# A change to a kernel

A Trainium2 kernel in Tile. Each change is traced through the code before it is run; then its result is given, and at the end why.

## The inputs

From the reference program:

~~~python
D_MODEL = 1024
BATCH = 1
SEQ = 512
DEPTH = 2
CHUNK = 64
D_MIX = D_MODEL
A_WIDTH = D_MIX // 4
A_HEADS = 4
A_HEAD_DIM = A_WIDTH // A_HEADS
A_BLOCK = 128
POOL_WINDOWS = (2, 4, 8, 16)
B_WIDTH = D_MIX // 4
B_GROUP_DIM = B_WIDTH // len(POOL_WINDOWS)
C_WIDTH = D_MIX - A_WIDTH - B_WIDTH
C_HEADS = 8
C_HEAD_DIM = C_WIDTH // C_HEADS
ROPE_BASE = 10000.0
IN_COLS = 2 * A_WIDTH + B_WIDTH + 4 * C_WIDTH
D_FF = ((8 * D_MODEL // 3 + 127) // 128) * 128
CONV_WIDTH = 3
EPS = 1e-6
kernel_name = "hybrid_gmlp_pool_retention_convffn"
_drawn_inputs = setup_inputs
def setup_inputs(seed: int = 0) -> dict:
    key = jax.random.key(seed)
    ks = jax.random.split(key, 20)
    f32 = jnp.float32
    nrm = lambda k, shape, s: jax.random.normal(k, shape, f32) * s
    return {
        "x": jax.random.normal(ks[0], (BATCH, SEQ, D_MODEL), f32),
        "norm1_g": 1.0 + nrm(ks[1], (DEPTH, D_MODEL), 0.05),
        "w_in": nrm(ks[2], (DEPTH, D_MODEL, IN_COLS), D_MODEL ** -0.5),
        "a_vnorm_g": 1.0 + nrm(ks[3], (DEPTH, A_WIDTH), 0.05),
        "a_ws": nrm(ks[4], (DEPTH, A_HEADS, A_BLOCK, A_BLOCK), 0.5 * A_BLOCK ** -0.5),
        "a_bs": 1.0 + nrm(ks[5], (DEPTH, A_HEADS, A_BLOCK), 0.1),
        "b_w": nrm(ks[6], (DEPTH, len(POOL_WINDOWS), B_GROUP_DIM, B_GROUP_DIM), B_GROUP_DIM ** -0.5),
        "b_scale": 1.0 + nrm(ks[7], (DEPTH, B_WIDTH), 0.1),
        "c_norm_g": 1.0 + nrm(ks[8], (DEPTH, C_WIDTH), 0.05),
        "w_out": nrm(ks[9], (DEPTH, D_MIX, D_MODEL), D_MIX ** -0.5),
        "norm2_g": 1.0 + nrm(ks[10], (DEPTH, D_MODEL), 0.05),
        "w_up": nrm(ks[11], (DEPTH, D_MODEL, 2 * D_FF), D_MODEL ** -0.5),
        "conv_w": nrm(ks[12], (DEPTH, CONV_WIDTH, 2 * D_FF), CONV_WIDTH ** -0.5),
        "conv_b": nrm(ks[13], (DEPTH, 2 * D_FF), 0.02),
        "w_down": nrm(ks[14], (DEPTH, D_FF, D_MODEL), D_FF ** -0.5),
        "final_g": 1.0 + nrm(ks[15], (D_MODEL,), 0.05),
    }
def setup_inputs(seed=0):
    import zlib
    import numpy as np
    out = dict(_drawn_inputs(seed))
    spreads = {}
    factors = {'a_vnorm_g': 6.905, 'conv_b': 3.031, 'c_norm_g': 2.773}
    for name, (base, spread) in spreads.items():
        noise = np.random.default_rng([zlib.crc32(name.encode()), seed]).standard_normal(out[name].shape)
        drawn = base * np.exp(spread * noise) if base else spread * noise
        out[name] = __import__('jax').numpy.asarray(drawn.astype(out[name].dtype))
    for name, factor in factors.items():
        out[name] = (out[name] * factor).astype(out[name].dtype)
    return out
~~~

## The kernel

This version passes the check below.

~~~python
from contextlib import ExitStack
import numpy as np
import concourse.bass as bass
import concourse.tile as tile
from concourse import mybir
from concourse._compat import with_exitstack
from concourse.masks import make_identity
F32 = mybir.dt.float32
F32R = mybir.dt.float32r
AF = mybir.ActivationFunctionType
ALU = mybir.AluOpType
AX = mybir.AxisListType
P = 128
D = 1024
T = 512
DEPTH = 2
KT = D // P
NT = T // P
AW = 256
CW = 512
HEADS = 8
DH = 64
CHUNK = 64
DFF = 2816
FT = DFF // P
NHALF = 2
FH = FT // NHALF
WINS = (2, 4, 8, 16)
EPS = 1e-6
C_N1, C_N2, C_VG, C_BS, C_CG, C_CW, C_CB = 0, 8, 16, 18, 20, 24, 24 + 3 * 2 * FT
LC = C_CB + 2 * FT
C_FG = DEPTH * LC
NV = C_FG + KT
SLOTS_PER_LAYER = 96
LOOK = 3
class Weights:
    def __init__(self, tc, ctx, wflat):
        self.nc = tc.nc
        self.w = wflat
        self.raw_pool = ctx.enter_context(tc.tile_pool(name="wraw", bufs=5))
        self.hi_pool = ctx.enter_context(tc.tile_pool(name="whi", bufs=LOOK + 2))
        self.lo_pool = ctx.enter_context(tc.tile_pool(name="wlo", bufs=LOOK + 2))
        self.n = DEPTH * SLOTS_PER_LAYER
        self.next = 0
        self.slots = {}
    def first(self, load_x):
        nc = self.nc
        for s in range(4):
            raw = self.raw_pool.tile([P, 2, T], F32, tag="raw", name=f"wr{s}")
            hi = self.hi_pool.tile([P, 2, T], F32R, tag="hi", name=f"wh{s}")
            lo = self.lo_pool.tile([P, 2, T], F32R, tag="lo", name=f"wl{s}")
            for i in range(2):
                r = raw[:, i]
                nc.sync.dma_start(out=r, in_=self.w[s, :, i * T : (i + 1) * T])
                load_x(2 * s + i)
                nc.scalar.copy(hi[:, i], r)
                nc.vector.tensor_tensor(out=lo[:, i], in0=r, in1=hi[:, i].bitcast(F32), op=ALU.subtract)
            self.slots[s] = tuple(t.rearrange("p a (b c) -> p (a b) c", c=P) for t in (hi, lo))
        self.next = 4
    def _emit(self, s):
        nc = self.nc
        src = self.raw_pool.tile([P, KT, P], F32, tag="raw", name=f"wr{s}")
        nc.sync.dma_start(out=src, in_=self.w[s].rearrange("p (k c) -> p k c", k=KT))
        hi = self.hi_pool.tile([P, KT, P], F32R, tag="hi", name=f"wh{s}")
        lo = self.lo_pool.tile([P, KT, P], F32R, tag="lo", name=f"wl{s}")
        nc.scalar.copy(hi, src)
        nc.vector.tensor_tensor(out=lo, in0=src, in1=hi.bitcast(F32), op=ALU.subtract)
        self.slots[s] = (hi, lo)
        self.slots.pop(s - LOOK - 2, None)
    def get(self, s):
        while self.next < min(self.n, s + LOOK + 1):
            self._emit(self.next)
            self.next += 1
        return self.slots[s]
@with_exitstack
def trunk(ctx: ExitStack, tc: tile.TileContext, xT, wflat, vec, ws_t, bias_t, bw, rope, dmask, cnt, sel, out):
    nc = tc.nc
    cp = ctx.enter_context(tc.tile_pool(name="const", bufs=1))
    lp = ctx.enter_context(tc.tile_pool(name="layer", bufs=1))
    up = ctx.enter_context(tc.tile_pool(name="units", bufs=45))
    pp = ctx.enter_context(tc.tile_pool(name="padded", bufs=4))
    sp = ctx.enter_context(tc.tile_pool(name="small", bufs=4))
    qsp = ctx.enter_context(tc.tile_pool(name="qs", bufs=4))
    psp = ctx.enter_context(tc.tile_pool(name="ps", bufs=8, space=bass.MemoryType.PSUM))
    W = Weights(tc, ctx, wflat)
    def U(name, dt=F32, cols=T):
        return up.tile([P, cols], dt, tag="u", name=name)
    def PS(name):
        return psp.tile([P, T], F32, tag="ps", name=name)
    def f(ap):
        return ap.bitcast(F32)
    def split(src, name, cols=T):
        hi = U(name + "h", F32R, cols)
        lo = U(name + "l", F32R, cols)
        nc.scalar.copy(hi, src)
        nc.vector.tensor_tensor(out=lo, in0=src, in1=f(hi), op=ALU.subtract)
        return hi, lo
    X = []
    vecs = cp.tile([P, NV], F32, name="vecs")
    ident = cp.tile([P, P], F32, name="ident")
    make_identity(nc, ident)
    ones = cp.tile([P, 1], F32, name="ones")
    nc.vector.memset(ones, 1.0)
    eps = cp.tile([P, 1], F32, name="eps")
    nc.vector.memset(eps, EPS)
    selt = cp.tile([P, 2], F32, name="selt")
    nc.gpsimd.dma_start(out=selt, in_=sel)
    cntt = cp.tile([P, 2, 17], F32, name="cntt")
    nc.gpsimd.dma_start(out=cntt, in_=cnt)
    dmp = ctx.enter_context(tc.tile_pool(name="dm", bufs=3))
    def rsqrt(src, n, scale, name):
        m = sp.tile([P, n], F32, tag="rm", name=name + "m")
        nc.vector.tensor_scalar(out=m, in0=src, scalar1=-0.5 * scale, scalar2=-0.5 * EPS, op0=ALU.mult, op1=ALU.add)
        r0 = sp.tile([P, n], F32, tag="r0", name=name + "a")
        nc.scalar.activation(out=r0, in_=src, func=AF.Sqrt, scale=scale, bias=eps)
        nc.vector.reciprocal(r0, r0)
        nc.vector.tensor_tensor(out=m, in0=m, in1=r0, op=ALU.mult)
        nc.vector.tensor_tensor(out=m, in0=m, in1=r0, op=ALU.mult)
        r = sp.tile([P, n], F32, tag="rr", name=name + "r")
        nc.vector.scalar_tensor_tensor(out=r, in0=m, scalar=1.5, in1=r0, op0=ALU.add, op1=ALU.mult)
        return r
    class Norm:
        def __init__(self, name, col):
            self.name, self.col = name, col
            self.h, self.l = [], []
            self.s = None
        def feed(self, k, parts=True):
            n = f"{self.name}_{k}"
            if parts:
                g = vecs[:, self.col + k : self.col + k + 1]
                hi = U(n + "h", F32R)
                lo = U(n + "l", F32R)
                nc.scalar.activation(out=hi, in_=X[k], func=AF.Identity, scale=g)
                nc.vector.scalar_tensor_tensor(out=lo, in0=X[k], scalar=g, in1=f(hi), op0=ALU.mult, op1=ALU.subtract)
                self.h.append(hi)
                self.l.append(lo)
            sq = U(n + "q")
            nc.scalar.activation(out=sq, in_=X[k], func=AF.Square)
            if k == 0:
                self.s = sq
            elif k == KT - 1:
                self.last = sq
            else:
                nc.vector.tensor_tensor(out=self.s, in0=self.s, in1=sq, op=ALU.add)
        def stats(self):
            n = self.name
            ss = PS(n + "ss")
            for b in range(NT):
                bs = slice(b * P, (b + 1) * P)
                nc.tensor.matmul(ss[:, b : b + 1], self.s[:, bs], ones, start=True, stop=False)
                nc.tensor.matmul(ss[:, b : b + 1], self.last[:, bs], ones, start=False, stop=True)
            self.tok = rsqrt(ss[:, :NT], NT, 1.0 / D, n)
        def spread(self, copy=True):
            n = self.name
            rb = PS(n + "rb")
            for b in range(NT):
                nc.tensor.matmul(
                    rb[:, b * P : (b + 1) * P],
                    self.tok[:, b : b + 1].to_broadcast([P, P]),
                    ident,
                    start=True,
                    stop=True,
                )
            self.bc = rb
            if copy:
                self.bc = U(n + "bc")
                nc.scalar.copy(self.bc, rb)
    def mm3(ps, wt, k, xh, xl, first, last):
        hi, lo = wt
        nc.tensor.matmul(ps, hi[:, k, :], xh, start=first, stop=False)
        nc.tensor.matmul(ps, hi[:, k, :], xl, start=False, stop=False)
        nc.tensor.matmul(ps, lo[:, k, :], xh, start=False, stop=last)
    def proj(name, s, hs, ls, order=range(KT)):
        wt = W.get(s)
        ps = PS(name)
        order = list(order)
        for i, k in enumerate(order):
            mm3(ps, wt, k, hs[k], ls[k], i == 0, i == KT - 1)
        return ps
    def token_proj(name, s0, nslots, ncols, hs, ls):
        per = D // ncols
        pack = T // ncols
        full = [PS(f"{name}{b}") for b in range(NT // pack)]
        banks = [full[b // pack][:, (b % pack) * ncols : (b % pack + 1) * ncols] for b in range(NT)]
        for i in range(nslots):
            hi, lo = W.get(s0 + i)
            hi = hi.rearrange("p k c -> p (k c)").rearrange("p (k c) -> p k c", c=ncols)
            lo = lo.rearrange("p k c -> p (k c)").rearrange("p (k c) -> p k c", c=ncols)
            for kk in range(per):
                k = i * per + kk
                for b in range(NT):
                    o = banks[b]
                    bs = slice(b * P, (b + 1) * P)
                    nc.tensor.matmul(o, hs[k][:, bs], hi[:, kk, :], start=k == 0 and b % pack == 0, stop=False)
                    nc.tensor.matmul(o, hs[k][:, bs], lo[:, kk, :], start=False, stop=False)
                    nc.tensor.matmul(o, ls[k][:, bs], hi[:, kk, :], start=False, stop=k == KT - 1 and b % pack == pack - 1)
        return banks
    def mixing(l, nm, nxt):
        base = l * SLOTS_PER_LAYER
        vc = l * LC
        hs, ls = nm.h, nm.l
        def col(c):
            return vecs[:, vc + c : vc + c + 1]
        wst = lp.tile([P, 4, P], F32, tag="wst", name=f"wst{l}")
        nc.gpsimd.dma_start(out=wst, in_=ws_t[l])
        nc.gpsimd.memset(wst[CHUNK:P, :, 0:CHUNK], 0.0)
        bit = lp.tile([P, 2, P], F32, tag="bit", name=f"bit{l}")
        nc.gpsimd.dma_start(out=bit, in_=bias_t[l])
        bwt = lp.tile([P, 2, P], F32, tag="bwt", name=f"bwt{l}")
        nc.gpsimd.dma_start(out=bwt, in_=bw[l])
        cosr, sinr = U(f"cos{l}"), U(f"sin{l}")
        nc.gpsimd.dma_start(out=cosr, in_=rope[0])
        nc.gpsimd.dma_start(out=sinr, in_=rope[1])
        vb = token_proj(f"v{l}_", base, 4, CW, hs, ls)
        nm.stats()
        V = []
        def v_begin():
            for b in range(NT):
                vf = U(f"vf{l}_{b}")
                nc.scalar.activation(out=vf, in_=vb[b], func=AF.Identity, scale=nm.tok[:, b : b + 1])
                V.append(vf)
        def v_center(bs):
            mus = []
            for b in bs:
                mu = sp.tile([P, HEADS], F32, tag="mu", name=f"mu{l}_{b}")
                mus.append(mu)
                nc.vector.reduce_sum(mu, V[b].rearrange("p (h e) -> p h e", h=HEADS), axis=AX.X)
            for b, mu in zip(bs, mus):
                nc.vector.tensor_scalar(out=mu, in0=mu, scalar1=1.0 / DH, scalar2=None, op0=ALU.mult)
            for b, mu in zip(bs, mus):
                v3 = V[b].rearrange("p (h e) -> p h e", h=HEADS)
                nc.vector.tensor_tensor(
                    out=v3, in0=v3, in1=mu.unsqueeze(2).to_broadcast([P, HEADS, DH]), op=ALU.subtract
                )
            for b in bs:
                V[b] = split(V[b], f"V{l}_{b}")
        def rotated(name, ps):
            t, w = U(name + "t"), U(name + "w")
            nc.vector.tensor_tensor(out=t, in0=ps, in1=cosr, op=ALU.mult)
            for i in range(4):
                j = i ^ 1
                nc.scalar.copy(w[32 * i : 32 * i + 32], ps[32 * j : 32 * j + 32])
            nc.vector.tensor_tensor(out=w, in0=w, in1=sinr, op=ALU.mult)
            nc.vector.tensor_tensor(out=t, in0=t, in1=w, op=ALU.add)
            return t
        halves = (slice(0, DH), slice(DH, P))
        QS = {}
        def q(p):
            ps = proj(f"q{l}_{p}", base + 4 + 3 * p, hs, ls)
            if p == 0:
                nm.spread()
                nc.vector.tensor_tensor(out=cosr, in0=cosr, in1=nm.bc, op=ALU.mult)
                nc.vector.tensor_tensor(out=sinr, in0=sinr, in1=nm.bc, op=ALU.mult)
                v_begin()
            t = rotated(f"rq{l}_{p}", ps)
            qs = [qsp.tile([P, 2, T], F32R, tag="qs", name=f"qs{l}_{p}_{o}") for o in range(2)]
            for o in range(2):
                a, b = halves[o], halves[1 - o]
                nc.scalar.copy(qs[o][a, 0], t[a])
                nc.vector.tensor_tensor(out=qs[o][a, 1], in0=t[a], in1=f(qs[o])[a, 0], op=ALU.subtract)
                nc.gpsimd.dma_start(out=f(qs[o])[b], in_=f(qs[o])[a])
            QS[p] = qs
        def k(p):
            qs = QS.pop(p)
            t = rotated(f"rk{l}_{p}", proj(f"k{l}_{p}", base + 5 + 3 * p, hs, ls))
            for o in range(2):
                a, b = halves[o], halves[1 - o]
                ks = U(f"ks{l}_{p}_{o}", F32R)
                nc.scalar.copy(ks[a], t[a])
                nc.vector.tensor_tensor(out=ks[b], in0=t[a], in1=f(ks)[a], op=ALU.subtract)
                stacks[2 * p + o] = qs[o], ks
        stacks = {}
        S = {}
        y_sb = {}
        yn = {}
        def scores(h):
            qs, ks = stacks.pop(h)
            dmt = dmp.tile([P, P + T], F32, tag="dm", name=f"dm{l}_{h}")
            nc.sync.dma_start(out=dmt, in_=dmask[h])
            res = []
            for i, blocks in enumerate((((0, 0, 512, 0),), ((1, 128, 384, 0),), ((3, 256, 256, 0), (2, 256, 256, 256)))):
                ps = PS(f"sc{l}_{h}_{i}")
                n = 0
                for j, t0, w, o in blocks:
                    js = slice(j * P, (j + 1) * P)
                    nc.tensor.matmul(ps[:, o : o + w], ks[:, js], qs[:, 0, t0 : t0 + w], start=True, stop=False)
                    nc.tensor.matmul(ps[:, o : o + w], ks[:, js], qs[:, 1, t0 : t0 + w], start=False, stop=True)
                    n = o + w
                sf = U(f"sf{l}_{h}_{i}", F32, n)
                if i < 2:
                    nc.vector.tensor_tensor(out=sf, in0=ps[:, :n], in1=dmt[:, P : P + n], op=ALU.mult)
                else:
                    nc.vector.tensor_tensor(
                        out=sf.rearrange("p (a t) -> p a t", a=2),
                        in0=ps.rearrange("p (a t) -> p a t", a=2),
                        in1=bass.AP(tensor=dmt.tensor, offset=dmt.offset, ap=[dmt.ap[0], [P, 2], [1, 256]]),
                        op=ALU.mult,
                    )
                res.append(split(sf, f"S{l}_{h}_{i}", n))
            S[h] = res
        def ymix(h):
            s = S.pop(h)
            ps = PS(f"y{l}_{h}")
            todo = ((0, 0, 0, 512, 0), (1, 1, 128, 384, 0), (2, 2, 256, 256, 256), (3, 2, 256, 256, 0))
            cs = slice(h * DH, (h + 1) * DH)
            for j, i, t0, w, o in todo:
                sh, sl = s[i]
                vh, vl = V[j]
                dst = ps[:DH, t0 : t0 + w]
                nc.tensor.matmul(dst, vh[:, cs], sh[:, o : o + w], start=j == 0, stop=False)
                nc.tensor.matmul(dst, vh[:, cs], sl[:, o : o + w], start=False, stop=False)
                nc.tensor.matmul(dst, vl[:, cs], sh[:, o : o + w], start=False, stop=j == 3)
            p, odd = divmod(h, 2)
            if not odd:
                y_sb[p] = U(f"ysb{l}_{p}")
            nc.scalar.copy(y_sb[p][odd * DH : odd * DH + DH], ps[:DH])
            if odd:
                ysq[p] = U(f"ysq{l}_{p}")
                nc.scalar.activation(out=ysq[p], in_=y_sb[p], func=AF.Square)
        ysq = {}
        yr = {}
        def yvar(p):
            sq = ysq.pop(p)
            vps = PS(f"yv{l}_{p}")
            for b in range(NT):
                nc.tensor.matmul(vps[:, 2 * b : 2 * b + 2], sq[:, b * P : (b + 1) * P], selt, start=True, stop=True)
            yr[p] = rsqrt(vps[:, : 2 * NT], 2 * NT, 1.0 / DH, f"yr{l}_{p}")
        def ycat(p):
            r = yr.pop(p)
            rb = PS(f"yb{l}_{p}")
            for b in range(NT):
                for o in range(2):
                    nc.tensor.matmul(
                        rb[o * DH : o * DH + DH, b * P : (b + 1) * P],
                        r[:, 2 * b + o : 2 * b + o + 1].to_broadcast([P, DH]),
                        ident,
                        start=True,
                        stop=True,
                    )
            y = y_sb.pop(p)
            nc.vector.scalar_tensor_tensor(out=y, in0=y, scalar=col(C_CG + p), in1=rb, op0=ALU.mult, op1=ALU.mult)
            g = yn.pop(p)
            nc.vector.tensor_tensor(out=g, in0=g, in1=y, op=ALU.mult)
            cat[4 + p] = split(g, f"c{l}_{4 + p}")
        cat = [None] * KT
        def gate(p):
            ps = proj(f"g{l}_{p}", base + 6 + 3 * p, hs, ls)
            g = U(f"gs{l}_{p}")
            nc.vector.tensor_tensor(out=g, in0=ps, in1=nm.bc, op=ALU.mult)
            nc.scalar.activation(out=g, in_=g, func=AF.Silu)
            yn[p] = g
        def pool(i):
            ps = proj(f"xb{l}_{i}", base + 18 + i, hs, ls)
            PAD = 16
            def padded(n):
                t = pp.tile([P, PAD + T], F32, tag="pad", name=f"{n}{l}_{i}")
                nc.gpsimd.memset(t[:, :PAD], 0.0)
                return t
            xb = padded("xbp")
            nc.vector.tensor_tensor(out=xb[:, PAD:], in0=ps, in1=nm.bc, op=ALU.mult)
            pooled = U(f"pl{l}_{i}")
            cur, win = xb, 1
            while win < WINS[2 * i + 1]:
                nxt_s = padded(f"s{win}_")
                a, b = cur[:, PAD:], cur[:, PAD - win : PAD + T - win]
                if 2 * win < WINS[2 * i + 1]:
                    nc.vector.tensor_tensor(out=nxt_s[:, PAD:], in0=a, in1=b, op=ALU.add)
                else:
                    nc.vector.scalar_tensor_tensor(
                        out=nxt_s[:, PAD:], in0=b, scalar=selt[:, 1:2], in1=a, op0=ALU.mult, op1=ALU.add
                    )
                cur, win = nxt_s, 2 * win
            nc.vector.scalar_tensor_tensor(
                out=pooled, in0=cur[:, PAD:], scalar=cntt[:, i, 16:17], in1=xb[:, PAD:], op0=ALU.mult, op1=ALU.subtract
            )
            edge = sp.tile([P, 16], F32, tag="edge", name=f"edge{l}_{i}")
            nc.vector.tensor_tensor(out=edge, in0=cur[:, PAD : PAD + 16], in1=cntt[:, i, :16], op=ALU.mult)
            nc.vector.tensor_tensor(out=pooled[:, :16], in0=edge, in1=xb[:, PAD : PAD + 16], op=ALU.subtract)
            return pooled
        def poolmap(i, pooled):
            mp = PS(f"bm{l}_{i}")
            nc.tensor.matmul(mp, bwt[:, i, :], pooled, start=True, stop=True)
            yb = U(f"yb{l}_{i}")
            nc.scalar.activation(out=yb, in_=mp, func=AF.Identity, scale=col(C_BS + i))
            cat[2 + i] = split(yb, f"c{l}_{2 + i}")
        def va_begin():
            ab = token_proj(f"va{l}_", base + 16, 2, AW, hs, ls)
            sv = sp.tile([P, NT], F32, tag="sv", name=f"sv{l}")
            va = []
            for b in range(NT):
                v = U(f"va{l}_{b}", F32, AW)
                nc.scalar.activation(out=v, in_=ab[b], func=AF.Gelu_apprx_tanh, scale=nm.tok[:, b : b + 1])
                junk = U(f"vj{l}_{b}", F32, AW)
                nc.scalar.activation(out=junk, in_=v, func=AF.Square, accum_out=sv[:, b : b + 1])
                va.append(v)
            rv = rsqrt(sv, NT, 1.0 / AW, f"rv{l}")
            for b in range(NT):
                nc.vector.tensor_scalar(out=va[b], in0=va[b], scalar1=rv[:, b : b + 1], scalar2=None, op0=ALU.mult)
            return va
        def spatial(va):
            gp = [PS(f"sg{l}_{i}") for i in range(2)]
            for b in range(NT):
                for h in range(4):
                    nc.tensor.matmul(
                        gp[h // 2][(h % 2) * DH : (h % 2) * DH + DH, b * P : (b + 1) * P],
                        va[b][:, h * DH : (h + 1) * DH],
                        wst[:, h, :],
                        start=True,
                        stop=True,
                    )
            res = []
            for i in range(2):
                o = U(f"sgo{l}_{i}")
                nc.vector.scalar_tensor_tensor(
                    out=o.rearrange("p (b t) -> p b t", b=NT),
                    in0=gp[i].rearrange("p (b t) -> p b t", b=NT),
                    scalar=col(C_VG + i),
                    in1=bit[:, i, :].unsqueeze(1).to_broadcast([P, NT, P]),
                    op0=ALU.mult,
                    op1=ALU.add,
                )
                res.append(o)
            return res
        def acat(i, o):
            ps = proj(f"u{l}_{i}", base + 20 + i, hs, ls)
            u = U(f"us{l}_{i}")
            nc.vector.tensor_tensor(out=u, in0=ps, in1=nm.bc, op=ALU.mult)
            nc.scalar.activation(out=u, in_=u, func=AF.Gelu_apprx_tanh)
            nc.vector.tensor_tensor(out=u, in0=u, in1=o, op=ALU.mult)
            cat[i] = split(u, f"c{l}_{i}")
        q(0)
        k(0)
        gate(0)
        v_center((0, 1))
        q(1)
        scores(0)
        v_center((2, 3))
        k(1)
        scores(1)
        gate(1)
        ymix(0)
        q(2)
        scores(2)
        ymix(1)
        k(2)
        scores(3)
        gate(2)
        yvar(0)
        ymix(2)
        q(3)
        scores(4)
        ymix(3)
        ycat(0)
        k(3)
        scores(5)
        gate(3)
        yvar(1)
        ymix(4)
        va = va_begin()
        scores(6)
        ymix(5)
        ycat(1)
        p0 = pool(0)
        scores(7)
        ymix(6)
        yvar(2)
        p1 = pool(1)
        ymix(7)
        ycat(2)
        sg = spatial(va)
        acat(0, sg[0])
        poolmap(0, p0)
        yvar(3)
        acat(1, sg[1])
        poolmap(1, p1)
        ycat(3)
        ch, cl = [c[0] for c in cat], [c[1] for c in cat]
        order = (4, 5, 6, 2, 0, 1, 3, 7)
        banks = {}
        def oproj(m, a, b):
            if m not in banks:
                banks[m] = PS(f"o{l}_{m}")
            wt = W.get(base + 22 + m)
            for i in range(a, b):
                k = order[i]
                mm3(banks[m], wt, k, ch[k], cl[k], i == 0, i == KT - 1)
        oproj(0, 0, KT - 2)
        oproj(1, 0, KT - 2)
        for m in range(KT):
            oproj(m, KT - 2 if m < 2 else 0, KT)
            ps = banks[m]
            nc.vector.tensor_tensor(out=X[m], in0=X[m], in1=ps, op=ALU.add)
            nxt.feed(m)
    def ffn(l, nm, nxt, parts):
        base = l * SLOTS_PER_LAYER + 30
        vc = l * LC
        hs, ls = nm.h, nm.l
        s = base
        up_ps = [proj(f"up{l}_0_0", s, hs, ls)]
        nm.stats()
        up_ps.append(proj(f"up{l}_0_1", s + 1, hs, ls))
        nm.spread()
        for hf in range(NHALF):
            G = []
            for j in range(hf * FH, hf * FH + FH):
                c2 = []
                for which in range(2):
                    n = f"{l}_{j}_{which}"
                    ps = up_ps.pop(0) if up_ps else proj("up" + n, s, hs, ls)
                    s += 1
                    t = which * FT + j
                    w = [vecs[:, vc + C_CW + i * 2 * FT + t : vc + C_CW + i * 2 * FT + t + 1] for i in range(3)]
                    u = U("uu" + n)
                    nc.vector.tensor_tensor(out=u, in0=ps, in1=nm.bc, op=ALU.mult)
                    c = U("cc" + n)
                    nc.scalar.activation(
                        out=c, in_=u, func=AF.Identity, scale=w[2], bias=vecs[:, vc + C_CB + t : vc + C_CB + t + 1]
                    )
                    for d in (1, 2):
                        nc.vector.scalar_tensor_tensor(
                            out=c[:, d:], in0=u[:, : T - d], scalar=w[2 - d], in1=c[:, d:], op0=ALU.mult, op1=ALU.add
                        )
                    if which == 0:
                        nc.scalar.activation(out=c, in_=c, func=AF.Silu)
                    c2.append(c)
                nc.vector.tensor_tensor(out=c2[0], in0=c2[0], in1=c2[1], op=ALU.mult)
                G.append(split(c2[0], f"G{l}_{j}"))
            if hf == NHALF - 1:
                warm = sp.tile([P, 1], F32, tag="warm", name=f"warm{l}")
                nc.scalar.activation(out=warm, in_=eps, func=AF.Sqrt)
            for m in range(KT):
                ps = PS(f"dn{l}_{hf}_{m}")
                for k in range(FH):
                    i = m * FH + k
                    mm3(ps, W.get(s + i // KT), i % KT, G[k][0], G[k][1], k == 0, k == FH - 1)
                nc.vector.tensor_tensor(out=X[m], in0=X[m], in1=ps, op=ALU.add)
                if hf == NHALF - 1:
                    nxt.feed(m, parts)
            s += FH
    nm = Norm("n1_0", C_N1)
    nc.scalar.dma_start(out=vecs, in_=vec)
    def load_x(k):
        xt = cp.tile([P, T], F32, name=f"x{k}")
        nc.sync.dma_start(out=xt, in_=xT[k])
        X.append(xt)
        nm.feed(k)
    W.first(load_x)
    for l in range(DEPTH):
        n2 = Norm(f"n2_{l}", l * LC + C_N2)
        mixing(l, nm, n2)
        last = l == DEPTH - 1
        nm = Norm(f"n1_{l + 1}", C_FG if last else (l + 1) * LC + C_N1)
        ffn(l, n2, nm, not last)
    xg = []
    for k in range(2):
        xg.append(U(f"xg{k}"))
        nc.scalar.activation(out=xg[k], in_=X[k], func=AF.Identity, scale=vecs[:, C_FG + k : C_FG + k + 1])
    nm.stats()
    nm.spread(copy=False)
    rb = nm.bc
    bc = U("fbc")
    nc.scalar.copy(bc, rb)
    for k in reversed(range(KT)):
        o = U(f"fin{k}")
        if k < 2:
            nc.gpsimd.tensor_tensor(out=o, in0=xg[k], in1=bc, op=ALU.mult)
        else:
            nc.vector.scalar_tensor_tensor(
                out=o, in0=X[k], scalar=vecs[:, C_FG + k : C_FG + k + 1], in1=rb, op0=ALU.mult, op1=ALU.mult
            )
        nc.sync.dma_start(out=out[k], in_=o)
def _tables():
    f = np.float32
    half = DH // 2
    inv = f(10000.0) ** (-np.arange(half, dtype=f) / f(half))
    ang = (np.arange(T, dtype=f)[:, None] * inv[None, :]).astype(f)
    c, s = np.cos(ang).T, np.sin(ang).T
    rope = np.stack([np.tile(c, (4, 1)), np.tile(np.concatenate([-s, s]), (2, 1))]).astype(f)
    lg = np.log1p(-np.exp2(-5.0 - np.arange(HEADS, dtype=np.float64)))
    s = np.arange(P)[:, None]
    t = np.arange(T)[None, :]
    ok = (s // CHUNK) <= (t // CHUNK)
    dm = np.where(ok[None], np.exp(lg[:, None, None] * np.abs(t - s)[None]) * DH**-0.5, 0.0)
    dmask = np.concatenate([np.zeros((HEADS, P, P)), dm], axis=2).astype(f)
    cnt = np.zeros((P, 2, 17), f)
    for i in range(2):
        for p in range(P):
            w = WINS[2 * i + p // DH]
            cnt[p, i, :16] = 1.0 / np.minimum(np.arange(16) + 1, w)
            cnt[p, i, 16] = 1.0 / w
    sel = np.zeros((P, 2), f)
    sel[:DH, 0] = 1.0
    sel[DH:, 1] = 1.0
    return rope, dmask, cnt, sel
def _pack_weights(w_in, w_out, w_up, w_down):
    slots = []
    def cols(w, idx):
        n = len(idx)
        return w[:, idx].reshape(-1, P, n).transpose(1, 0, 2)
    r = np.arange
    for l in range(DEPTH):
        w = w_in[l]
        v = cols(w, 1792 + r(CW))
        slots += [v[:, 2 * i : 2 * i + 2].reshape(P, D) for i in range(4)]
        for p in range(4):
            slots += [cols(w, b + p * P + r(P)).reshape(P, D) for b in (768, 1280, 2304)]
        va = cols(w, AW + r(AW))
        slots += [va[:, 4 * i : 4 * i + 4].reshape(P, D) for i in range(2)]
        slots += [cols(w, 512 + p * P + r(P)).reshape(P, D) for p in range(2)]
        slots += [cols(w, p * P + r(P)).reshape(P, D) for p in range(2)]
        slots += [cols(w_out[l], m * P + r(P)).reshape(P, D) for m in range(KT)]
        for hf in range(NHALF):
            for j in range(hf * FH, hf * FH + FH):
                slots += [cols(w_up[l], which * DFF + j * P + r(P)).reshape(P, D) for which in range(2)]
            d = w_down[l][hf * FH * P : (hf + 1) * FH * P]
            d = d.reshape(FH, P, KT, P).transpose(1, 2, 0, 3).reshape(P, FH, D)
            slots += [d[:, i] for i in range(FH)]
    return np.stack(slots)
def kernel(**inputs):
    import concourse.bacc as _bacc
    from concourse.bass_utils import run_bass_kernel_spmd as _run
    a = {k: np.asarray(v) for k, v in inputs.items()}
    def c(v):
        return v.reshape(-1, P).T
    vec = []
    for l in range(DEPTH):
        vec += [c(a["norm1_g"][l]), c(a["norm2_g"][l]), c(a["a_vnorm_g"][l]), c(a["b_scale"][l]), c(a["c_norm_g"][l])]
        vec += [c(a["conv_w"][l, i]) for i in range(3)] + [c(a["conv_b"][l])]
    vec.append(c(a["final_g"]))
    rope, dmask, cnt, sel = _tables()
    bias_t = np.repeat(a["a_bs"].reshape(DEPTH, 2, 2, 1, P), DH, axis=3).reshape(DEPTH, 2, P, P).transpose(0, 2, 1, 3)
    bw = np.zeros((DEPTH, P, 2, P), a["b_w"].dtype)
    for g in range(4):
        o = (g % 2) * DH
        bw[:, o : o + DH, g // 2, o : o + DH] = a["b_w"][:, g]
    arrays = {
        "xT": a["x"][0].T.reshape(KT, P, T),
        "wflat": _pack_weights(a["w_in"], a["w_out"], a["w_up"], a["w_down"]),
        "vec": np.concatenate(vec, axis=1),
        "ws_t": a["a_ws"].transpose(0, 3, 1, 2),
        "bias_t": bias_t,
        "bw": bw,
        "rope": rope,
        "dmask": dmask,
        "cnt": cnt,
        "sel": sel,
    }
    nc = _bacc.Bacc("TRN2", target_bir_lowering=False, num_devices=1)
    feed, args = {}, []
    for name, v in arrays.items():
        v = np.ascontiguousarray(v)
        feed[f"in_{name}_dram"] = v
        args.append(nc.dram_tensor(f"in_{name}_dram", v.shape, mybir.dt.from_np(v.dtype), kind="ExternalInput").ap())
    args.append(nc.dram_tensor("out_0_dram", (KT, P, T), F32, kind="ExternalOutput").ap())
    with tile.TileContext(nc) as tc:
        trunk(tc, *args)
    r = _run(nc, [feed], core_ids=[0])
    y = r.results[0]["out_0_dram"]
    return np.ascontiguousarray(y.reshape(D, T).T)[None]
~~~

## The check

Each version is built for the chip and then run in the instruction-level simulator with its race detector on. The run must end, and the outputs must be finite and agree with the reference within bounds. A version can fail by a data race, a semaphore race, a deadlock, NaN or inf, wrong values, a read of memory that it has not written, or a refusal by the build. The simulator fills memory that was never written with NaN and refuses most reads of bytes that still belong to an earlier tile. Tile gives a tile its slot at its first write; tiles of one tag take their slots in the order in which the code first writes them, while other ready work may be reordered; a deadlock over slots is found when the kernel is built.

## Change 1, to the kernel above

~~~diff
--- before.py
+++ after.py
@@ -33,6 +33,15 @@
 NV = C_FG + KT
 SLOTS_PER_LAYER = 96
 LOOK = 3
+MIX = (
+    "Q0 K0 G0 v01 Q1 s0 v23 K1 s1 G1 y0 Q2 s2 y1 K2 s3 B0 y2 Q3 s4 y3 K3 s5 y4 r01 A s6 y5 m0 c0 G2 s7 y6 c1 G3 y7 B1 "
+    "a U0 r23 U1 m1 c2 c3"
+).split()
+WIDE = {"A": 2}
+SLOT = {}
+for _n in MIX:
+    if _n[0] in "QKGBUA":
+        SLOT[_n] = 4 + sum(WIDE.get(m, 1) for m in SLOT)
 class Weights:
     def __init__(self, tc, ctx, wflat):
         self.nc = tc.nc
@@ -73,11 +82,11 @@
             self.next += 1
         return self.slots[s]
 @with_exitstack
-def trunk(ctx: ExitStack, tc: tile.TileContext, xT, wflat, vec, ws_t, bias_t, bw, rope, dmask, cnt, sel, out):
+def trunk(ctx: ExitStack, tc: tile.TileContext, xT, wflat, vec, ws_t, bias_t, bw, rope, dmask, vdec, geps, cnt, sel, out):
     nc = tc.nc
     cp = ctx.enter_context(tc.tile_pool(name="const", bufs=1))
     lp = ctx.enter_context(tc.tile_pool(name="layer", bufs=1))
-    up = ctx.enter_context(tc.tile_pool(name="units", bufs=45))
+    up = ctx.enter_context(tc.tile_pool(name="units", bufs=39))
     pp = ctx.enter_context(tc.tile_pool(name="padded", bufs=4))
     sp = ctx.enter_context(tc.tile_pool(name="small", bufs=4))
     qsp = ctx.enter_context(tc.tile_pool(name="qs", bufs=4))
@@ -107,12 +116,25 @@
     nc.gpsimd.dma_start(out=selt, in_=sel)
     cntt = cp.tile([P, 2, 17], F32, name="cntt")
     nc.gpsimd.dma_start(out=cntt, in_=cnt)
-    dmp = ctx.enter_context(tc.tile_pool(name="dm", bufs=3))
-    def rsqrt(src, n, scale, name):
+    dmt = cp.tile([P, HEADS, P], F32, name="dmt")
+    nc.gpsimd.dma_start(out=dmt, in_=dmask)
+    dect = cp.tile([P, NT, HEADS], F32, name="dect")
+    nc.gpsimd.dma_start(out=dect, in_=vdec)
+    epst = cp.tile([P, 4, NT, 2], F32, name="epst")
+    nc.gpsimd.dma_start(out=epst, in_=geps)
+    def rsqrt(src, n, scale, name, eps_t=None):
         m = sp.tile([P, n], F32, tag="rm", name=name + "m")
-        nc.vector.tensor_scalar(out=m, in0=src, scalar1=-0.5 * scale, scalar2=-0.5 * EPS, op0=ALU.mult, op1=ALU.add)
         r0 = sp.tile([P, n], F32, tag="r0", name=name + "a")
-        nc.scalar.activation(out=r0, in_=src, func=AF.Sqrt, scale=scale, bias=eps)
+        if eps_t is None:
+            nc.vector.tensor_scalar(
+                out=m, in0=src, scalar1=-0.5 * scale, scalar2=-0.5 * EPS, op0=ALU.mult, op1=ALU.add
+            )
+            nc.scalar.activation(out=r0, in_=src, func=AF.Sqrt, scale=scale, bias=eps)
+        else:
+            nc.vector.scalar_tensor_tensor(
+                out=m, in0=src, scalar=-0.5 * scale, in1=eps_t, op0=ALU.mult, op1=ALU.subtract
+            )
+            nc.scalar.activation(out=r0, in_=m, func=AF.Sqrt, scale=-2.0)
         nc.vector.reciprocal(r0, r0)
         nc.vector.tensor_tensor(out=m, in0=m, in1=r0, op=ALU.mult)
         nc.vector.tensor_tensor(out=m, in0=m, in1=r0, op=ALU.mult)
@@ -215,9 +237,18 @@
         nm.stats()
         V = []
         def v_begin():
+            gt = sp.tile([P, NT, HEADS], F32, tag="gt", name=f"gt{l}", bufs=1)
+            nc.vector.tensor_tensor(
+                out=gt, in0=dect, in1=nm.tok.unsqueeze(2).to_broadcast([P, NT, HEADS]), op=ALU.mult
+            )
             for b in range(NT):
                 vf = U(f"vf{l}_{b}")
-                nc.scalar.activation(out=vf, in_=vb[b], func=AF.Identity, scale=nm.tok[:, b : b + 1])
+                nc.vector.tensor_tensor(
+                    out=vf.rearrange("p (h e) -> p h e", h=HEADS),
+                    in0=vb[b].rearrange("p (h e) -> p h e", h=HEADS),
+                    in1=gt[:, b, :].unsqueeze(2).to_broadcast([P, HEADS, DH]),
+                    op=ALU.mult,
+                )
                 V.append(vf)
         def v_center(bs):
             mus = []
@@ -246,7 +277,7 @@
         halves = (slice(0, DH), slice(DH, P))
         QS = {}
         def q(p):
-            ps = proj(f"q{l}_{p}", base + 4 + 3 * p, hs, ls)
+            ps = proj(f"q{l}_{p}", base + SLOT[f"Q{p}"], hs, ls)
             if p == 0:
                 nm.spread()
                 nc.vector.tensor_tensor(out=cosr, in0=cosr, in1=nm.bc, op=ALU.mult)
@@ -262,7 +293,7 @@
             QS[p] = qs
         def k(p):
             qs = QS.pop(p)
-            t = rotated(f"rk{l}_{p}", proj(f"k{l}_{p}", base + 5 + 3 * p, hs, ls))
+            t = rotated(f"rk{l}_{p}", proj(f"k{l}_{p}", base + SLOT[f"K{p}"], hs, ls))
             for o in range(2):
                 a, b = halves[o], halves[1 - o]
                 ks = U(f"ks{l}_{p}_{o}", F32R)
@@ -275,8 +306,6 @@
         yn = {}
         def scores(h):
             qs, ks = stacks.pop(h)
-            dmt = dmp.tile([P, P + T], F32, tag="dm", name=f"dm{l}_{h}")
-            nc.sync.dma_start(out=dmt, in_=dmask[h])
             res = []
             for i, blocks in enumerate((((0, 0, 512, 0),), ((1, 128, 384, 0),), ((3, 256, 256, 0), (2, 256, 256, 256)))):
                 ps = PS(f"sc{l}_{h}_{i}")
@@ -286,17 +315,14 @@
                     nc.tensor.matmul(ps[:, o : o + w], ks[:, js], qs[:, 0, t0 : t0 + w], start=True, stop=False)
                     nc.tensor.matmul(ps[:, o : o + w], ks[:, js], qs[:, 1, t0 : t0 + w], start=False, stop=True)
                     n = o + w
-                sf = U(f"sf{l}_{h}_{i}", F32, n)
+                d = dmt[:, h]
                 if i < 2:
-                    nc.vector.tensor_tensor(out=sf, in0=ps[:, :n], in1=dmt[:, P : P + n], op=ALU.mult)
+                    nc.vector.tensor_tensor(out=ps[:, :P], in0=ps[:, :P], in1=d, op=ALU.mult)
                 else:
-                    nc.vector.tensor_tensor(
-                        out=sf.rearrange("p (a t) -> p a t", a=2),
-                        in0=ps.rearrange("p (a t) -> p a t", a=2),
-                        in1=bass.AP(tensor=dmt.tensor, offset=dmt.offset, ap=[dmt.ap[0], [P, 2], [1, 256]]),
-                        op=ALU.mult,
-                    )
-                res.append(split(sf, f"S{l}_{h}_{i}", n))
+                    nc.vector.memset(ps[:, :P], 0.0)
+                    dd = ps[:, P : 3 * P].rearrange("p (a t) -> p a t", a=2)
+                    nc.vector.tensor_tensor(out=dd, in0=dd, in1=d.unsqueeze(1).to_broadcast([P, 2, P]), op=ALU.mult)
+                res.append(split(ps[:, :n], f"S{l}_{h}_{i}", n))
             S[h] = res
         def ymix(h):
             s = S.pop(h)
@@ -319,12 +345,19 @@
                 nc.scalar.activation(out=ysq[p], in_=y_sb[p], func=AF.Square)
         ysq = {}
         yr = {}
-        def yvar(p):
-            sq = ysq.pop(p)
-            vps = PS(f"yv{l}_{p}")
-            for b in range(NT):
-                nc.tensor.matmul(vps[:, 2 * b : 2 * b + 2], sq[:, b * P : (b + 1) * P], selt, start=True, stop=True)
-            yr[p] = rsqrt(vps[:, : 2 * NT], 2 * NT, 1.0 / DH, f"yr{l}_{p}")
+        def yvar(ps):
+            n = 2 * NT
+            vps = PS(f"yv{l}_{ps[0]}")
+            for i, p in enumerate(ps):
+                sq = ysq.pop(p)
+                for b in range(NT):
+                    o = i * n + 2 * b
+                    nc.tensor.matmul(vps[:, o : o + 2], sq[:, b * P : (b + 1) * P], selt, start=True, stop=True)
+            m = n * len(ps)
+            et = epst[:, ps[0] : ps[-1] + 1].rearrange("p a b o -> p (a b o)")
+            r = rsqrt(vps[:, :m], m, 1.0 / DH, f"yr{l}_{ps[0]}", et)
+            for i, p in enumerate(ps):
+                yr[p] = r[:, i * n : (i + 1) * n]
         def ycat(p):
             r = yr.pop(p)
             rb = PS(f"yb{l}_{p}")
@@ -344,13 +377,13 @@
             cat[4 + p] = split(g, f"c{l}_{4 + p}")
         cat = [None] * KT
         def gate(p):
-            ps = proj(f"g{l}_{p}", base + 6 + 3 * p, hs, ls)
+            ps = proj(f"g{l}_{p}", base + SLOT[f"G{p}"], hs, ls)
             g = U(f"gs{l}_{p}")
             nc.vector.tensor_tensor(out=g, in0=ps, in1=nm.bc, op=ALU.mult)
             nc.scalar.activation(out=g, in_=g, func=AF.Silu)
             yn[p] = g
         def pool(i):
-            ps = proj(f"xb{l}_{i}", base + 18 + i, hs, ls)
+            ps = proj(f"xb{l}_{i}", base + SLOT[f"B{i}"], hs, ls)
             PAD = 16
             def padded(n):
                 t = pp.tile([P, PAD + T], F32, tag="pad", name=f"{n}{l}_{i}")
@@ -384,7 +417,7 @@
             nc.scalar.activation(out=yb, in_=mp, func=AF.Identity, scale=col(C_BS + i))
             cat[2 + i] = split(yb, f"c{l}_{2 + i}")
         def va_begin():
-            ab = token_proj(f"va{l}_", base + 16, 2, AW, hs, ls)
+            ab = token_proj(f"va{l}_", base + SLOT["A"], 2, AW, hs, ls)
             sv = sp.tile([P, NT], F32, tag="sv", name=f"sv{l}")
             va = []
             for b in range(NT):
@@ -422,60 +455,46 @@
                 res.append(o)
             return res
         def acat(i, o):
-            ps = proj(f"u{l}_{i}", base + 20 + i, hs, ls)
+            ps = proj(f"u{l}_{i}", base + SLOT[f"U{i}"], hs, ls)
             u = U(f"us{l}_{i}")
             nc.vector.tensor_tensor(out=u, in0=ps, in1=nm.bc, op=ALU.mult)
             nc.scalar.activation(out=u, in_=u, func=AF.Gelu_apprx_tanh)
             nc.vector.tensor_tensor(out=u, in0=u, in1=o, op=ALU.mult)
             cat[i] = split(u, f"c{l}_{i}")
-        q(0)
-        k(0)
-        gate(0)
-        v_center((0, 1))
-        q(1)
-        scores(0)
-        v_center((2, 3))
-        k(1)
-        scores(1)
-        gate(1)
-        ymix(0)
-        q(2)
-        scores(2)
-        ymix(1)
-        k(2)
-        scores(3)
-        gate(2)
-        yvar(0)
-        ymix(2)
-        q(3)
-        scores(4)
-        ymix(3)
-        ycat(0)
-        k(3)
-        scores(5)
-        gate(3)
-        yvar(1)
-        ymix(4)
-        va = va_begin()
-        scores(6)
-        ymix(5)
-        ycat(1)
-        p0 = pool(0)
-        scores(7)
-        ymix(6)
-        yvar(2)
-        p1 = pool(1)
-        ymix(7)
-        ycat(2)
-        sg = spatial(va)
-        acat(0, sg[0])
-        poolmap(0, p0)
-        yvar(3)
-        acat(1, sg[1])
-        poolmap(1, p1)
-        ycat(3)
+        state = {}
+        def step(name):
+            kind, i = name[0], [int(c) for c in name[1:]]
+            if kind == "Q":
+                q(i[0])
+            elif kind == "K":
+                k(i[0])
+            elif kind == "G":
+                gate(i[0])
+            elif kind == "v":
+                v_center(i)
+            elif kind == "s":
+                scores(i[0])
+            elif kind == "y":
+                ymix(i[0])
+            elif kind == "r":
+                yvar(i)
+            elif kind == "c":
+                ycat(i[0])
+            elif kind == "A":
+                state["va"] = va_begin()
+            elif kind == "B":
+                state[i[0]] = pool(i[0])
+            elif kind == "m":
+                poolmap(i[0], state[i[0]])
+            elif kind == "a":
+                state["sg"] = spatial(state["va"])
+            elif kind == "U":
+                acat(i[0], state["sg"][i[0]])
+        for name in MIX:
+            step(name)
         ch, cl = [c[0] for c in cat], [c[1] for c in cat]
-        order = (4, 5, 6, 2, 0, 1, 3, 7)
+        place = {"c": 4, "m": 2, "U": 0}
+        order = [place[n[0]] + int(n[1]) for n in MIX if n[0] in place]
         banks = {}
         def oproj(m, a, b):
             if m not in banks:
@@ -578,10 +597,14 @@
     rope = np.stack([np.tile(c, (4, 1)), np.tile(np.concatenate([-s, s]), (2, 1))]).astype(f)
     lg = np.log1p(-np.exp2(-5.0 - np.arange(HEADS, dtype=np.float64)))
     s = np.arange(P)[:, None]
-    t = np.arange(T)[None, :]
-    ok = (s // CHUNK) <= (t // CHUNK)
-    dm = np.where(ok[None], np.exp(lg[:, None, None] * np.abs(t - s)[None]) * DH**-0.5, 0.0)
-    dmask = np.concatenate([np.zeros((HEADS, P, P)), dm], axis=2).astype(f)
+    t = np.arange(P)[None, :]
+    same = (s // CHUNK) == (t // CHUNK)
+    late = np.where(same[None], np.exp(2.0 * lg[:, None, None] * (s - t)[None]), 0.0)
+    dmask = np.where((s <= t)[None], 1.0, late).astype(f).transpose(1, 0, 2)
+    pos = (np.arange(NT)[None, :] * P + np.arange(P)[:, None]).astype(np.float64)
+    vdec = (np.exp(-lg[None, None, :] * pos[:, :, None]) * DH**-0.5).astype(f)
+    grow = 0.5 * EPS * np.exp(-2.0 * lg[None, None, :] * pos[:, :, None])
+    geps = grow.reshape(P, NT, 4, 2).transpose(0, 2, 1, 3).astype(f)
     cnt = np.zeros((P, 2, 17), f)
     for i in range(2):
         for p in range(P):
@@ -591,7 +614,7 @@
     sel = np.zeros((P, 2), f)
     sel[:DH, 0] = 1.0
     sel[DH:, 1] = 1.0
-    return rope, dmask, cnt, sel
+    return rope, dmask, vdec, geps, cnt, sel
 def _pack_weights(w_in, w_out, w_up, w_down):
     slots = []
     def cols(w, idx):
@@ -602,12 +625,13 @@
         w = w_in[l]
         v = cols(w, 1792 + r(CW))
         slots += [v[:, 2 * i : 2 * i + 2].reshape(P, D) for i in range(4)]
-        for p in range(4):
-            slots += [cols(w, b + p * P + r(P)).reshape(P, D) for b in (768, 1280, 2304)]
-        va = cols(w, AW + r(AW))
-        slots += [va[:, 4 * i : 4 * i + 4].reshape(P, D) for i in range(2)]
-        slots += [cols(w, 512 + p * P + r(P)).reshape(P, D) for p in range(2)]
-        slots += [cols(w, p * P + r(P)).reshape(P, D) for p in range(2)]
+        offs = {"Q": 768, "K": 1280, "G": 2304, "B": 512, "U": 0}
+        for n in SLOT:
+            if n == "A":
+                va = cols(w, AW + r(AW))
+                slots += [va[:, 4 * i : 4 * i + 4].reshape(P, D) for i in range(2)]
+            else:
+                slots.append(cols(w, offs[n[0]] + int(n[1]) * P + r(P)).reshape(P, D))
         slots += [cols(w_out[l], m * P + r(P)).reshape(P, D) for m in range(KT)]
         for hf in range(NHALF):
             for j in range(hf * FH, hf * FH + FH):
@@ -627,7 +651,7 @@
         vec += [c(a["norm1_g"][l]), c(a["norm2_g"][l]), c(a["a_vnorm_g"][l]), c(a["b_scale"][l]), c(a["c_norm_g"][l])]
         vec += [c(a["conv_w"][l, i]) for i in range(3)] + [c(a["conv_b"][l])]
     vec.append(c(a["final_g"]))
-    rope, dmask, cnt, sel = _tables()
+    rope, dmask, vdec, geps, cnt, sel = _tables()
     bias_t = np.repeat(a["a_bs"].reshape(DEPTH, 2, 2, 1, P), DH, axis=3).reshape(DEPTH, 2, P, P).transpose(0, 2, 1, 3)
     bw = np.zeros((DEPTH, P, 2, P), a["b_w"].dtype)
     for g in range(4):
@@ -642,6 +666,8 @@
         "bw": bw,
         "rope": rope,
         "dmask": dmask,
+        "vdec": vdec,
+        "geps": geps,
         "cnt": cnt,
         "sel": sel,
     }
~~~

### Trace

1. The diff, in order.
- `MIX`, `WIDE`, `SLOT`: a step list and a weight-slot table.
- `trunk`: new inputs `vdec`, `geps`.
- Pool "units": `bufs=45` becomes `bufs=39`, tag "u", which every `U()` tile uses.
- Pool "dm" is removed. `dmt` [P,8,128], `dect` [P,4,8] and `epst` [P,4,4,2] are constants loaded by gpsimd DMA.
- `rsqrt`: optional `eps_t` branch.
- `v_begin`: `gt` tile, four DVE products out of PSUM.
- `q`, `k`, `gate`, `pool`, `va_begin`, `acat`: slot indices from `SLOT`.
- `scores`: mask multiplied in PSUM, `memset` of columns 0:128, `sf` gone.
- `yvar`: takes a list of pairs.
- Call list replaced by `step`; `order` is derived.
- `_tables`, `_pack_weights`, `kernel`: matching host arrays.

2. Slots. The right side is summed before insertion: Q0 4, K0 5, G0 6, Q1 7, K1 8, G1 9, Q2 10, K2 11, B0 12, Q3 13, K3 14, A 15 and 16, G2 17, G3 18, B1 19, U0 20, U1 21. The next is 22, matching `base + 22 + m`. `_pack_weights` walks the same dict, with offsets 768/1280/2304/512/0 as before. Calls to `W.get` rise monotonically, so no slot is popped early.

3. Does the decay algebra hold? V of position s is scaled by gamma^-s, and y_t comes out as gamma^-t times the true one. For s<=t the factor is 1. For s>t in one chunk, `late` is gamma^(2(s-t)), giving gamma^(s-t) after removing gamma^-t. For another chunk it is 0. Centering is linear per head. The norm gets variance times gamma^-2t, and `m = -0.5*scale*src - geps`, with Sqrt of `-2.0*m`, gives variance plus EPS*gamma^-2t. Largest case: head 0, t=511, exp(16.2) about 1.1e7, squared about 1e14, finite in fp32. The algebra closes.

4. Score columns. i=0: block 0 diagonal at 0:128. i=1: block 1 from t=128, diagonal at 0:128. i=2: block 3 occupies 0:256 over t=256..511, so 0:128 must be zero and 128:256 is diagonal; block 2 occupies 256:512 with its diagonal at 256:384. `ps[:, P : 3 * P]` is 128:384. `dmask` transposed (1,0,2) has s on partitions. The PSUM writes are fp32 DVE writes, and each DVE instruction has at most one PSUM tensor input, as the Trainium skill's PSUM page requires. `split` reads PSUM on ScalarE and VectorE, ordered through `hi`.

5. `yvar`: columns `i*8 + 2*b`, m=16, inside one bank; `epst[:, a:b]` flattens as (pair, block, half), the same order. r01 follows y3; r23 follows y7. Tag "rr": tok, r01, rv, r23 fit 4. `order` is 2,4,5,0,1,3,6,7, each index once. `dmt`, `dect` and `epst` are written by their DMAs before use. SBUF shrinks.

6. Do 39 "u" slots suffice? A program-order count alone is not decisive, because later ready matmuls may release tiles while an earlier allocation waits. So each holder needs its releasing instruction examined. The place with long holders is `ffn`, first half, hf=0, FH=11.

7. First trip, j=0: `hs` 8 and `ls` 8 from n2 (norm squares freed by `nm.stats()`), `bc` 1 from `nm.spread()`: 17. Add u0, c0, u1, c1; u0 frees after its taps, so the peak is 17+3=20. `split` then leaves 2 G tiles. Middle trip, j=5: 17+10 G, peak 30. Last trip of the half, j=10: 17+20 G=37 at entry. `u` for which=0 makes 38, `c` 39, u0 frees to 38, `u` for which=1 makes 39, and `c = U("cc" + n)` for which=1 asks for the 40th.

8. Can one of the 39 be released without that c?
- u1: read by the activation that writes c1 and by the taps into c1. No.
- c0: read by `in0=c2[0], in1=c2[1]`, which needs c1. No.
- `bc`: read by every later `uu` tile, and those come after c1 in tag order. No.
- `hs`, `ls`: read by the hf=1 `proj` calls for j=11..21. Those read weight slots beyond the hf=0 down slots, and their PSUM results drain through `uu` tiles behind c1. No.
- G 0..9: read by `mm3(ps, W.get(s + i // KT), i % KT, G[k][0], G[k][1], ...)` for all m=0..7.

9. Could down matmuls with k=0..9 run ahead for all eight m and free G 0..9? Eight PSUM banks exist, so PSUM alone does not forbid it. Weights do: each m leaves k=10 pending, since G[10] comes from c0*c1. The pending indices i=m*11+10 are 10, 21, 32, 43, 54, 65, 76, 87, in weight slots 1, 2, 4, 5, 6, 8, 9, 10. `hi_pool` and `lo_pool` have `LOOK + 2` = 5 buffers. Slots 1, 2, 4, 5, 6 fill all five, so slot 8 cannot be written, and m=7's reads of G[0..9] in slots 9 and 10 never start. Every G tile stays held.

10. So c1 waits for a slot, and every holder waits, directly or through weights, for c1. The 20 G tiles take slots earlier in tag order, so no reordering makes c1 come sooner. With 45 slots the same peak of 40 fits, which agrees with the passing code. The removal of `sf` eases only the mixing phase and leaves this count unchanged.

11. Elsewhere: hf=1 feed(6) has 22 G + 14 parts + s + sq = 38, which fits. Mixing has PE work that can release score tiles early; it needs no verdict.

12. Weighing: masks, epsilon, slots and order hold. The pool cut leaves `ffn` one slot short, a cycle independent of schedule and found when the kernel is built, before any value is computed. The forecast is a deadlock over the "u" slots.

Verdict before the run: it deadlocks (chance of passing: 4 in 100).

### Result

The version deadlocked.

~~~text
DeadlockException: Deadlock detected!
Tile s1_1_1_5885 (needed by I-5886, InstMemset from kernel.py::390) is waiting for a slot of tag 'pad' of pool 'padded' (bufs=4); all of that tag's slots are held by s1_1_0_5281, s2_1_0_5284, xbp1_0_5277, xbp1_1_5881.
Tile cc0_10_1_2916 (needed by I-2917, InstActivation from kernel.py::535) is waiting for a slot of tag 'u' of pool 'units' (bufs=39); all of that tag's slots are held by G0_0h_2121, G0_0l_2122, G0_1h_2201, G0_1l_2202, G0_2h_2281, G0_2l_2282, G0_3h_2361, G0_3l_2362, G0_4h_2441, G0_4l_2442, G0_5h_2521, G0_5l_2522, G0_6h_2601, G0_6l_2602, G0_7h_2681, G0_7l_2682, G0_8h_2761, G0_8l_2762, G0_9h_2841, G0_9l_2842, cc0_10_0_2878, n2_0_0h_1767, n2_0_0l_1768, n2_0_1h_1780, n2_0_1l_1781, n2_0_2h_1819, n2_0_2l_1820, n2_0_3h_1858, n2_0_3l_1859, n2_0_4h_1897, n2_0_4l_1898, n2_0_5h_1936, n2_0_5l_1937, n2_0_6h [cut]
Tile wh59_3052 (needed by I-3054, InstTensorCopy from kernel.py::75) is waiting for a slot of tag 'hi' of pool 'whi' (bufs=5); all of that tag's slots are held by wh53_2847, wh54_2885, wh56_2958, wh57_2990, wh58_3022.
Tile wr64_3208 (needed by I-3209, InstDMACopy from kernel.py::72) is waiting for a slot of tag 'raw' of pool 'wraw' (bufs=5); all of that tag's slots are held by wr59_3050, wr60_3082, wr61_3114, wr62_3146, wr63_3176.
If the tiles on a line above must be live at the same time, raise bufs= for their tag or give some of them another tag.
  line 681, in kernel: with tile.TileContext(nc) as tc:
~~~

## Trying a fix

Step 7 found it: with `bufs=39`, `cc0_10_1` is the fortieth live "u" tile beside the held `G0_0h` to `G0_9l` and `cc0_10_0`. `wh59` waiting for a "hi" slot is step 9's weight block. The "u" count must return to at least 40; 45 also leaves mixing room.

~~~diff
--- before.py
+++ after.py
@@ -87,5 +87,5 @@
     cp = ctx.enter_context(tc.tile_pool(name="const", bufs=1))
     lp = ctx.enter_context(tc.tile_pool(name="layer", bufs=1))
-    up = ctx.enter_context(tc.tile_pool(name="units", bufs=39))
+    up = ctx.enter_context(tc.tile_pool(name="units", bufs=45))
     pp = ctx.enter_context(tc.tile_pool(name="padded", bufs=4))
     sp = ctx.enter_context(tc.tile_pool(name="small", bufs=4))
~~~

Forty-five slots cover the peak of 40 in `ffn`. Space fits: dropping "dm" frees 7680 bytes per partition, and `dmt`, `dect`, `epst` and `gt` take 4480, so the total is below the passing version's. The risk is mixing, where the delayed `yvar` holds `ysq` tiles longer and program order exceeds 45 near scores 5 to 7; `ymix` matmuls can run ahead in free PSUM banks and release score tiles. Values, not yet compared, rest on the decay algebra, which holds. Chance of passing: 88 in 100.

The patched version passed the check.

The run confirms that 45 "u" slots let the whole kernel build, mixing included, and that masks, epsilon, slots and order give values within bounds; the patched version was not run on a chip. The patch cures the fault and gives up the pool cut. A count of 40 was not run, though layer 0's mixing had already found its slots with 39 in the failing build. "near scores 5 to 7" is too late a start: by the same count, `pool(0)`, after `scores(3)`, already makes the 46th tile.

## Why change 1 failed

The deciding rule is in the message: a tile waits while all slots of its tag are held. Steps 7 to 10 apply it rightly, to a count and to the holders. Before the change 45 slots protected `ffn`, whose lines the diff leaves alone. The "pad" line shows a layer 1 memset running ahead, which is a side effect, and the patched version keeps `bufs=4` there and builds.

On a chip. The build stops while the instructions are being ordered, so no program exists and nothing reaches a chip.

The trace in hindsight. The forecast was right, by the real cause. Step 7 decided it with its count up to the 40th tile, and steps 8 and 9 showed that no holder can be released.

Step 2 is false in "Calls to `W.get` rise monotonically": `oproj` asks for 22, 23, then 22 again. This is harmless, since `get(23)` emits through 26 and that pops only 21.

Step 9's slot 8 is indeed unwritable, though the message shows relative slot 7, wh59, already waiting.

Step 11 left mixing on a guess, "can release score tiles early". The failing build bears the guess out for layer 0: first writes of a tag keep code order, so when `cc0_10_1` waited, every "u" tile of layer 0's mixing had already had its slot, with 39. That build did not settle layer 1's mixing, since `ffn` of layer 0 was stuck. The patched version's pass settles both layers for 45 slots.

To carry over. When a change cuts `bufs` of a tag shared by several phases, recount the peak in every phase, including those the diff leaves alone. Then test whether matmuls running ahead can free a holder, or whether pending last terms pin the weight slots.
